# A change to a kernel

A Trainium2 kernel in raw Bass. Each change is traced through the code before it is run; then its result is given, and at the end why.

## The inputs

From the reference program:

~~~python
D_MODEL = 1024
BATCH = 1
SEQ = 256
DEPTH = 2
HEAD_DIM = 64
DIL_PATTERNS = ((128, 1), (512, 4), (2048, 16))
DIL_HEADS = 4
N_DIL_SUB = DIL_HEADS * len(DIL_PATTERNS)
DIL_QKV = N_DIL_SUB * HEAD_DIM
DIL_OUT = DIL_HEADS * HEAD_DIM
DIL_BLOCK = 64
WIN_HALF = 128
WIN_BLOCK = 128
WIN_Q = D_MODEL
WIN_Q_HEADS = WIN_Q // HEAD_DIM
WIN_KV_HEADS = 4
WIN_KV = WIN_KV_HEADS * HEAD_DIM
N_BRANCH = 2
SPLITS = (DIL_QKV, 2 * DIL_QKV, 3 * DIL_QKV,
          3 * DIL_QKV + WIN_Q, 3 * DIL_QKV + WIN_Q + WIN_KV, 3 * DIL_QKV + WIN_Q + 2 * WIN_KV)
IN_COLS = 3 * DIL_QKV + WIN_Q + 2 * WIN_KV + N_BRANCH * D_MODEL
N_EXPERTS = 16
CAPACITY_FACTOR = 2
D_EXPERT = 1024
RMS_EPS = 1e-6
NEG_INF = -1e30
N_MIXERS = 2
EPS = 1e-6
MEM_LEN = 256
MIX_WIDTH = D_MODEL
MEM_HEADS = 4
MEM_HEAD_DIM = 64
MEM_WIDTH = MEM_HEADS * MEM_HEAD_DIM
SEQ_WIDTH = MIX_WIDTH - MEM_WIDTH
A_HEAD_DIM = 64
A_HEADS = SEQ_WIDTH // A_HEAD_DIM
A_KV_RANK = 256
IDX_HEADS = 8
IDX_DIM = 64
Q_BLOCK = 128
def setup_inputs(seed=0):
    out = dict(first_inputs(seed))
    for name, value in second_inputs(seed + 1).items():
        if name != "x":
            out[name + "_2"] = value
    return out
def setup_inputs(seed=0):
    import zlib
    import numpy as np
    out = dict(_drawn_inputs(seed))
    spreads = {}
    factors = {'mem_norm_2': 8.0,
     'ffn_norm_2': 8.0,
     'a_kv_norm_2': 2.77,
     'b_conv_b_2': 9.134,
     'peer_u_2': 2.906,
     'b_d_skip_2': 3.565,
     'b_out_norm_2': 4.943}
    for name, (base, spread) in spreads.items():
        noise = np.random.default_rng([zlib.crc32(name.encode()), seed]).standard_normal(out[name].shape)
        drawn = base * np.exp(spread * noise) if base else spread * noise
        out[name] = __import__('jax').numpy.asarray(drawn.astype(out[name].dtype))
    for name, factor in factors.items():
        out[name] = (out[name] * factor).astype(out[name].dtype)
    return out
~~~

## The kernel

This version passes the check below. Parts that the changes do not touch are left out, as marked.

~~~python
from contextlib import ExitStack
import concourse.bass as bass
from concourse import mybir
F32 = mybir.dt.float32
U32 = mybir.dt.uint32
ALU = mybir.AluOpType
ACT = mybir.ActivationFunctionType
AX_X = mybir.AxisListType.X
P = 128
NEG = -1.0e30
LOW = -3.0e38
PF = {}
# ... lines 13 to 15 left out
    at = 0
# ... lines 17 to 19 left out
        PF[name] = (at, at + n)
        at += n
    PF["all"] = (0, at)
    at = 0
# ... lines 24 to 28 left out
    at = 0
# ... lines 30 to 55 left out
        self.e, self.done, self.at, self.n, self.in_order, self.met = e, done, at, 0, in_order, {}
    def wait_ge(self, sem, value):
        if value > self.met.get(id(sem), 0):
            self.met[id(sem)] = value
            self.e.wait_ge(sem, value)
    def did(self, inst, *names):
        inst.then_inc(self.done, 1)
        self.n += 1
        for name in names:
            self.at.put(name, self.done, self.n)
        if self.in_order:
            self.wait_ge(self.done, self.n)
# ... lines 68 to 75 left out
    def take(self, name):
        k = self.order.pop(0)
        before, self.held[k] = self.held.get(k), name
        self.order.append(k)
        return k, before
# ... lines 81 to 84 left out
def program(nc, I, out):
    ctx = ExitStack()
    with ctx:
# ... lines 88 to 92 left out
        HT = sb("HT", [P, 8, 256])
        wbuf = sb("wbuf", [P, 6, 4096])
        co = sb("co", [P, CO["all"][1]])
        pf = sb("pf", [P, PF["all"][1]])
        X = sb("X", [P, 2, 1024])
        sm = sb("sm", [P, 512])
        cbuf = sb("cbuf", [P, 2, 1536])
        ar = sb("ar", [P, 16384])
# ... lines 101 to 104 left out
        tensor_done, vector_done, scalar_done, pool_done = (sem(n) for n in (
            "tensor_done", "vector_done", "scalar_done", "pool_done"))
# ... lines 107 to 114 left out
        at = Marks()
# ... lines 116 to 127 left out
        def ps(job):
            return PS[place[job]]
# ... lines 130 to 140 left out
        part, rstd2 = small(4, 2), small(8, 2)
# ... lines 142 to 151 left out
        MT = arv(2048, 4096, "p (c t) -> p c t", c=8)
# ... lines 153 to 210 left out
        def win_units(l):
            mx = small(48, 32)
            us = []
            for kvp in range(2):
                for j in range(4):
                    for i in range(2):
# ... lines 217 to 221 left out
                        scores, soft, pv = [], [], []
# ... lines 223 to 251 left out
        wr = arv(13680, 13808, "p (c n) -> p c n", c=8)
# ... lines 253 to 285 left out
        def mem_units(p, l, QM, tiles):
            mx, nm, den = small(208, 8), small(216, 8), small(224, 8)
            us = []
            for hp in range(2):
                for i in range(tiles):
                    scores, soft, pv = [], [], []
# ... lines 292 to 310 left out
        def a_units():
            us = []
            for hp in range(6):
                for i in range(2):
                    w = 128 + 128 * i
                    scores, soft, pv = [], [], []
# ... lines 317 to 339 left out
        QT = arv(0, 4096, "p (c t) -> p c t", c=16)
# ... lines 341 to 346 left out
        SS = arv(4352, 4864, "p (c n) -> p c n", c=4)
# ... lines 348 to 368 left out
        bTM = cbuf[:, 0, 1024:1536].rearrange("p (k h n) -> p k h n", k=2, h=2)
        tb_b = [cbuf[:, 0, 256:768], cbuf[:, 0, 768:1280]]
        pb_b = [[bXD[:, i, 0:512], cbuf[:, 1, 1024:1536]] for i in range(2)]
# ... lines 372 to 378 stand in the diff
        def expert_rows(name, k):
            if name not in in_spare:
                return wtile(name)[:, k, :]
# ... lines 382 to 389 left out
        def sync_program(S):
            count, tiles = {}, Ring(6)
            def load_parts(name, src, nk, n):
                k, before = tiles.take(name)
                if before:
                    S.wait_ge(*at[f"{before}.used"])
# ... lines 396 to 401 left out
            def table(name, src, n, k, before):
                if before:
                    S.wait_ge(*at[f"{before}.used"])
                S.land(S.e.dma_start(cbuf[:, k, 0:n], src), table_landed[k], count, name)
            def row(name, key):
                a, b = PR[key]
                S.land(S.e.dma_start(gb, I["pr"][0:1, a:b].to_broadcast([P, b - a])), landed["row"], count, name)
# ... lines 409 to 438 left out
                    load(f"m{l}.wo{h}", I["w_out"][l], 512 * h, 8, 512)
            def expert_tiles(l):
                m = f"m{l}."
# ... lines 442 to 448 stand in the diff
                    in_spare[name] = k
                    a = 0
                    for piece in spare[k]:
# ... lines 452 to 465 left out
                for g in range(4):
                    gate_up(g)
                    if g == 1 and l:
                        S.wait_ge(*at["x1.xe3.1"])
                        S.land(S.e.dma_start(Y[:, :, :], I["mem_2"][0].rearrange("(i p) n -> p i n", p=P)),
# ... lines 471 to 477 left out
            for i in range(2):
                S.land(S.e.dma_start(X[:, i, :], I["x"][0, 128 * i:128 * i + 128, :]), landed["x"], count)
# ... lines 480 to 521 left out
            S.wait_ge(*at["p0.y1"])
# ... lines 523 to 543 left out
        def tensor_program(T):
            banks = Ring(8)
            def take(job, keep=False):
                k, before = banks.take(job)
                if before:
                    T.wait_ge(*at[f"{before}.out"])
                place[job] = k
                if keep:
                    banks.keep(k)
                return PS[k]
# ... lines 554 to 559 left out
            def tr(o, i):
                return T.e.transpose(o, i, ident[0:i.shape[0], 0:i.shape[0]])
# ... lines 562 to 572 left out
            def norm_of(p, i):
                T.wait_ge(*at[f"{p}.a{i}"])
                T.wait_ge(*at[f"{p}.b{i}"])
                for k in range(2):
                    b = take(f"{p}.t{i}{k}")
                    for n in range(4):
                        m = tr(b[:, 128 * n:128 * n + 128], Y[:, i, 512 * k + 128 * n:512 * k + 128 * n + 128])
                    T.did(m, f"{p}.t{i}{k}")
# ... lines 581 to 598 left out
            def tile(name):
                T.wait_ge(*at[name])
                return wtile(name)
            def attend(p, units, lag):
                opened = set()
                for k in range(len(units) + lag + 1):
                    if k < len(units):
                        banks = {}
                        for bi, c0, w, q, kk in units[k]["scores"]:
                            if bi not in banks:
                                banks[bi] = take(f"{p}.s{k}.{bi}")
                            left = sum(x[0] == bi and x[1] > c0 for x in units[k]["scores"])
# ... lines 611 to 614 left out
                    if 0 <= j < len(units):
                        T.wait_ge(*at[f"{p}.n{j}"])
                        blk = units[j]["blk"]
                        for c in range(0, len(blk), 4):
                            b = take(f"{p}.t{j}.{c}")
                            for n, a in enumerate(blk[c:c + 4]):
                                m = tr(b[:, 128 * n:128 * n + 128], units[j]["tb"][:, a:a + 128])
# ... lines 622 to 624 left out
                    if j >= 0 and units[j]["pv"]:
# ... lines 626 to 635 left out
                            a = 128 * (units[j]["ni"] * b + i0)
                            m = T.e.matmul(ps(job)[po:po + 64, c0:c0 + w], v, pb[pair][:, a:a + w],
                                           start=start, stop=stop, tile_position=(0, po))
# ... lines 639 to 651 stand in the diff
                for n, (job, w, kind, x, _, _) in enumerate(jobs):
                    v = tile(f"m{l}.w{w}")
                    done = [f"m{l}.w{w}.used"] if n + 1 == len(jobs) or jobs[n + 1][1] != w else []
                    if kind in "TE":
                        proj_T(f"m{l}.{job}", v, x, *done, rhs=HE if kind == "E" else HT)
# ... lines 657 to 661 left out
            def gates(l):
                for c in range(16):
                    v = tile(f"m{l}.w{8 + c // 4}")
                    b = take(f"m{l}.g{c}")
                    T.did(mm(b[:, 0:256], [(v[:, d, 128 * (c % 4):128 * (c % 4) + 128], HT[:, d, :]) for d in range(8)]),
                          f"m{l}.g{c}", *([f"m{l}.w{8 + c // 4}.used"] if c % 4 == 3 else []))
                    yield
            def mixer(l):
# ... lines 670 to 689 left out
                for j in TS4:
                    proj_T(f"{p}ya{j}", v, j, *([p + "wa.used"] if j == 6 else []), rhs=OAT)
                for m in range(4):
                    T.wait_ge(*at[f"{p}ob{m}.out"])
                for half in range(2):
# ... lines 695 to 701 stand in the diff
                    for h in range(4):
                        b = take(f"rel{q}.{h}")
                        T.did(mm(b[:, 0:511], [(rb[:, 4 * q + h:4 * q + h + 1].to_broadcast([32, 128]), oh)]), f"rel{q}.{h}")
                    yield
            def memory():
# ... lines 707 to 710 left out
                for l in range(2):
                    v = tile(f"mem.w{l}")
                    proj_T(f"mem.k{l}", v, 0)
                    for i in range(2):
                        proj_N(f"mem.v{l}{i}", v, i, 256, 256, *([f"mem.w{l}.used"] if i else []))
# ... lines 716 to 726 stand in the diff
                T.did(m, p + "rl")
                T.wait_ge(*at[p + "rl.out"])
                b = take(p + "rt", keep=True)
                for i in range(2):
                    m = tr(b[:, 16 * i:16 * i + 16], rtT[:, 128 * i:128 * i + 128])
                T.did(m, p + "rt")
                T.wait_ge(*at[p + "af"])
                for i in range(2):
                    m = tr(b[0:16, 128 + 128 * i:256 + 128 * i], af[:, i, :])
# ... lines 736 to 739 left out
                for i in range(2):
                    m = tr(b[:, 16 * i:16 * i + 16], mT[:, 128 * i:128 * i + 128])
# ... lines 742 to 815 left out
            def mix_a():
# ... lines 817 to 867 left out
                def halves(job, v, a, *names):
                    b = take(job)
                    for k, pairs in chunks(v, a, HT):
# ... lines 871 to 888 left out
            def prep_both():
                wo = [tile(f"ma.wo{half}") for half in range(2)]
                def out_product(half, i, chunks):
                    job = f"ma.r{half}{i}"
                    if 6 in chunks:
                        take(job)
                    for c in chunks:
                        T.wait_ge(*at["mm.o.out" if c > 5 else f"ma.os{c // 2}.out"])
                        m = T.e.matmul(ps(job)[:, :], aOT[:, c, 128 * i:128 * i + 128], wo[half][:, c, :],
                                       start=(c == 6), stop=(c == 5))
                    if 5 in chunks:
                        T.did(m, job, *([f"ma.wo{half}.used"] if i else []))
# ... lines 901 to 921 stand in the diff
                    yield
            def route(l, i, q):
                p = f"rt{l}{i}{q}"
                T.wait_ge(*at[f"keys{l}"])
                for name in ([f"p1{i}.q{q}.out"] if l else [f"p0.q{4 * q}.out", f"p0.q{4 * q + 2}.out"] if q > 1 else
                             [f"p0.w{q}{i}.out"]):
                    T.wait_ge(*at[name])
                b = take(p)
                for k in range(4):
                    m = mm(b[:, 128 * k:128 * k + 128], [(QT[:, 4 * q + k, 128 * i:128 * i + 128], KS[l][:, k % 2, :])])
# ... lines 932 to 934 left out
            def turn_tile(p, src, n):
                for c in range(0, n, 4):
                    b = take(f"{p}.t{c}")
                    for k in range(min(4, n - c)):
                        m = tr(b[:, 128 * k:128 * k + 128], src[:, 128 * (c + k):128 * (c + k) + 128])
                    T.did(m, f"{p}.t{c}")
            def chunks_tile(job, i, v, c0, n, *names):
                b = take(job)
                for k in range(n):
                    m = mm(b[:, 128 * k:128 * k + 128],
                           [(v[:, c, c0 + 128 * k:c0 + 128 * k + 128], HT[:, c, 128 * i:128 * i + 128]) for c in range(8)])
                T.did(m, job, *names)
            def mix_b(i):
                p = f"b{i}."
                Hi = [HT[:, c, 128 * i:128 * i + 128] for c in range(8)]
# ... lines 950 to 1055 left out
            def stage(l, i, after, side, rate):
                acc = [take(f"acc{l}{i}.{n}", keep=True) for n in range(2)]
                routed[0] = False
                for q in range(4):
                    nxt = route(l, i, q + 1) if q < 3 else iter(()) if after is None else route(l, after, 0)
# ... lines 1061 to 1075 left out
                    drain(nxt)
# ... lines 1077 to 1092 left out
        def vector_program(V):
            def copy(o, i, *names):
                V.did(V.e.tensor_copy(o, i), *names)
            def tt(o, a, b, op, *names):
                V.did(V.e.tensor_tensor(o, a, b, op), *names)
            def ts(o, i, s1, s2, op0, op1, *names):
                if op1 is None:
                    V.did(V.e.tensor_scalar(o, i, s1, None, op0), *names)
                else:
                    V.did(V.e.tensor_scalar(o, i, s1, s2, op0, op1), *names)
            def stt(o, i, s, i1, op0, op1, *names):
                V.did(V.e.scalar_tensor_tensor(out=o, in0=i, scalar=s, in1=i1, op0=op0, op1=op1), *names)
# ... lines 1105 to 1119 left out
            def scaled(p, i, src=X):
                V.wait_ge(*at[f"{p}.r{i}"])
                ts(half_of(Y, i, 0), half_of(src, i, 0), rstd2[:, i:i + 1], None, ALU.mult, None, f"{p}.a{i}")
            def gained_part(p, gname, i, k):
                job, g0 = f"{p}.t{i}{k}", PF[gname][0] + 4 * k
                V.wait_ge(*at[job])
                tt(HT[:, 4 * k:4 * k + 4, 128 * i:128 * i + 128], ps(job)[:, :].rearrange("p (k t) -> p k t", k=4),
                   pf[:, g0:g0 + 4].unsqueeze(2).to_broadcast([P, 4, 128]), ALU.mult, job + ".out")
# ... lines 1128 to 1139 left out
            def square(p, i, h):
                x = half_of(X, i, h)
                V.did(V.e.tensor_tensor_reduce(arv(15104, 15616), x, x, 1.0, 0.0, ALU.mult, ALU.add, sums[:, i, h:h + 1]),
                      f"{p}.ss{i}{h}")
# ... lines 1144 to 1151 left out
            def attend(p, units, lag, nt, after=None):
                for k in range(len(units) + lag + 1):
                    yield
                    if k < len(units):
# ... lines 1156 to 1174 left out
                        if "sink" in u:
                            stt(u["nm"], u["m"], -1.0, u["nsink"], ALU.mult, ALU.min, f"{p}.nm{k}")
                        else:
                            ts(u["nm"], u["m"], -1.0, None, ALU.mult, None, f"{p}.nm{k}")
                    if 0 <= k - 1 < len(units):
# ... lines 1180 to 1182 left out
                        for gi, g in enumerate(u["soft"]):
                            a0, n = g["cols"][0], 128 * len(u["blk"]) // len(u["soft"])
                            ts(u["tb"][:, a0:a0 + n], u["tb"][:, a0:a0 + n], g["den"], None, ALU.mult, None,
                               *([f"{p}.n{k - 1}"] if gi + 1 == len(u["soft"]) else []))
                    j = k - lag
                    if 0 <= j < len(units):
                        u, nb = units[j], len(units[j]["blk"])
                        for c in range(0, nb, 4):
                            if (j + c // 4) % 2 == 0:
                                job, m = f"{p}.t{j}.{c}", min(4, nb - c)
                                V.wait_ge(*at[job])
                                if u["before"] >= 0:
                                    V.wait_ge(*at[f"{p}.pv{u['before']}"])
# ... lines 1196 to 1202 stand in the diff
                        x = half_of(X, i, half)
                        tt(x, x, ps(f"{p}r{half}{i}")[:, :], ALU.add, f"{p}r{half}{i}.out")
                        if (half, i) == (1, 0):
                            mean_a(nxt, 0)
# ... lines 1207 to 1218 stand in the diff
                        evac(f"m{l}.{job}", dst, scale)
                    yield
            def gates(l):
                for c in range(16):
                    job = f"m{l}.g{c}"
                    V.wait_ge(*at[job])
                    ts(GT[:, c, :], ps(job)[:, 0:256], gain(f"bgate{l}", c), None, ALU.add, None, job + ".out")
                    yield
            def mixer(l):
# ... lines 1228 to 1230 left out
                ts(ns_win, B(f"sink{l}"), -1.0, None, ALU.mult, None)
# ... lines 1232 to 1257 left out
                for n, j in enumerate(TS4):
# ... lines 1259 to 1262 left out
                    tt(MT[:, j:j + 2, :], MT[:, j:j + 2, :], tmp, ALU.add, f"{p}mt{n}")
                residual(p, f"x{l}", f"norm_ffn{l}")
# ... lines 1265 to 1282 left out
            def experts(l, extra):
                p = f"x{l}."
                m1, s1 = small(16, 2), small(18, 2)
                V.wait_ge(*at[p + "rl"])
                copy(rtT, ps(p + "rl")[0:16, 0:256], p + "rl.out")
# ... lines 1288 to 1294 stand in the diff
                    ts(af[:, i, :], af[:, i, :], s1[:, i:i + 1], None, ALU.mult, None, *([p + "af"] if i else []))
                V.wait_ge(*at[p + "afT"])
                copy(aT, b[0:16, 128:384], p + "rt.out")
# ... lines 1298 to 1302 left out
                ts(mT, src, 0.0, None, ALU.is_lt, None, p + "mT")
# ... lines 1304 to 1307 left out
                stt(ky, b[:, 64:96].rearrange("p (i n) -> p i n", i=2), 1.0, mk, ALU.add, ALU.mult, p + "mk.out")
                ts(ky, ky, 1.0, None, ALU.subtract, None)
                for e0, e1 in ((0, 4), (4, 16)):
                    for i in range(2):
                        tt(PA[:, i, 32 * e0:32 * e1].rearrange("p (e c) -> p e c", c=32),
                           C("iota").unsqueeze(1).to_broadcast([P, e1 - e0, 32]),
                           ky[:, i, e0:e1].unsqueeze(2).to_broadcast([P, e1 - e0, 32]), ALU.is_equal,
                           *([f"{p}pa{min(e0, 1)}"] if i else []))
                def pick(g, k):
                    job, g0 = f"{p}xe{g}.{k}", PF[f"norm_ffn{l}"][0] + 4 * k
                    V.wait_ge(*at[job])
                    tt(XE[:, g, 4 * k:4 * k + 4, :], ps(job)[:, :].rearrange("p (c n) -> p c n", c=4),
                       pf[:, g0:g0 + 4].unsqueeze(2).to_broadcast([P, 4, 128]), ALU.mult, job + ".out")
                pick(0, 0)
                pick(0, 1)
                V.wait_ge(*at[f"{p}g0.w5.used"])
# ... lines 1324 to 1381 left out
            def mix_a():
# ... lines 1383 to 1386 left out
                def index_sum(i):
                    w = 128 + 128 * i
                    for h in range(8):
                        V.wait_ge(*at[f"ma.rl{i}.{h}.out"])
# ... lines 1391 to 1396 left out
                for i in range(2):
                    stt(aCK[:, i, :], aCK[:, i, :], rstd2[:, i:i + 1], B("kvn"), ALU.mult, ALU.mult, *(["ma.ck"] if i else []))
# ... lines 1399 to 1402 left out
                for i in range(2):
# ... lines 1404 to 1411 left out
                    ts(aSC[:, i, 0:w], src, -2.0e38, NEG, ALU.is_ge, ALU.mult)
# ... lines 1413 to 1422 left out
            def prep_both():
                def add(half, i):
                    V.wait_ge(*at[f"ma.r{half}{i}"])
                    x = half_of(X, i, half)
                    tt(x, x, ps(f"ma.r{half}{i}")[:, :], ALU.add, f"ma.r{half}{i}.out")
# ... lines 1428 to 1445 stand in the diff
                scaled("p0", 1)
                route_head(1)
                gi = GA[:, 0, 0:32].rearrange("p (h n) -> p h n", h=2)
                tt(gi, BS, BS[:, :, 0:1].to_broadcast([P, 2, 16]), ALU.subtract, "rt000.gi")
                gate_row(1)
                gates_of("rt000", gi)
            def route_head(h):
                p = "rt000"
                for c in (2 * h, 2 * h + 1):
                    top16(TS[:, c, :], TIU[:, c, :], SS[:, c, :], R2[:, 0:128])
                copy(TIF[:, 2 * h:2 * h + 2], TIU[:, 2 * h:2 * h + 2], *([p + ".ss"] if h else []))
                tt(CA[:, h].rearrange("p (a b) -> p a b", a=16), TS[:, 2 * h, :].unsqueeze(2).to_broadcast([P, 16, 16]),
                   TS[:, 2 * h + 1, :].unsqueeze(1).to_broadcast([P, 16, 16]), ALU.add)
                top16(BS[:, h, :], PO[:, h, :], CA[:, h, :], R2[:, 0:256])
                ts(PQ[:, 0, h], PO[:, h], 4, None, ALU.logical_shift_right, None)
                ts(PQ[:, 1, h], PO[:, h], 15, None, ALU.bitwise_and, None)
                copy(PQF[:, :, h], PQ[:, :, h])
                io = C("iota")[:, 0:16].unsqueeze(1).to_broadcast([P, 16, 16])
                e3 = EQ[:, 256 * h:256 * h + 256].rearrange("p (k a) -> p k a", k=16)
                for n in range(2):
                    tt(e3, PQF[:, n, h].unsqueeze(2).to_broadcast([P, 16, 16]), io, ALU.is_equal)
                    tt(e3, e3, TIF[:, 2 * h + n].unsqueeze(1).to_broadcast([P, 16, 16]), ALU.mult)
                    red(I12[:, n, h], e3, ALU.add)
# ... lines 1469 to 1477 stand in the diff
                m = small(424, 1)
                V.wait_ge(*at[f"{p}.sq"])
                ts(m, m, 1.0 / n, 1e-6, ALU.mult, ALU.add, f"{p}.ms")
            def rstd_row(p):
# ... lines 1482 to 1486 left out
                ts(z, z, -0.5, 1.5, ALU.mult, ALU.add)
                tt(y, y, z, ALU.mult, f"{p}.r")
                return y
            def turn_tile(p, i, gname, n):
                for c in range(0, n, 4):
                    m, job = min(4, n - c), f"{p}.t{c}"
                    g0 = PF[gname][0] + c
                    V.wait_ge(*at[job])
                    tt(HT[:, c:c + m, 128 * i:128 * i + 128],
                       ps(job)[:, 0:128 * m].rearrange("p (k t) -> p k t", k=m),
                       pf[:, g0:g0 + m].unsqueeze(2).to_broadcast([P, m, 128]), ALU.mult, job + ".out")
            def norm_tile(p, i, gname):
# ... lines 1499 to 1503 left out
                turn_tile(p, i, gname, 8)
# ... lines 1505 to 1519 left out
            def mix_b(i):
# ... lines 1521 to 1612 left out
                for half in range(2):
                    yield
                    V.wait_ge(*at[f"{p}r{half}"])
# ... lines 1616 to 1677 left out
            def stage(l, i, after, side, rate):
                routed[0] = False
                for q in range(4):
                    nxt = route(l, i, q + 1) if q < 3 else iter(()) if after is None else route(l, after, 0)
# ... lines 1682 to 1692 left out
                    drain(nxt)
# ... lines 1694 to 1734 left out
        def scalar_program(A):
            count = {}
            def copy(o, i, *names):
                A.did(A.e.copy(o, i), *names)
            def act(o, i, f, *names, **kw):
                A.did(A.e.activation(o, i, f, **kw), *names)
            def square(p, i, h, src=X):
                act(junk, half_of(src, i, h), ACT.Square, f"{p}.ss{i}{h}", accum_out=sums[:, i, h:h + 1])
            def scaled(p, i, src=X):
                A.wait_ge(*at[f"{p}.r{i}"])
                act(half_of(Y, i, 1), half_of(src, i, 1), ACT.Copy, f"{p}.b{i}", scale=rstd2[:, i:i + 1])
# ... lines 1746 to 1750 left out
            def gained_part(p, gname, i, k):
                job = f"{p}.t{i}{k}"
                A.wait_ge(*at[job])
                for n in range(4):
                    act(HT[:, 4 * k + n, 128 * i:128 * i + 128], ps(job)[:, 128 * n:128 * n + 128], ACT.Copy,
                        *([job + ".out"] if n == 3 else []), scale=gain(gname, 4 * k + n))
            def norm(p, gname, ready, src=X, halves=HALVES):
                for i, h in halves:
                    A.wait_ge(*at[ready(i, h)])
# ... lines 1760 to 1770 stand in the diff
                act(small(511, 1), rstd2[:, 1:2], ACT.Exp)
            def evac(job, dst, scale=1.0):
                A.wait_ge(*at[job])
                src = ps(job)[:, 0:512] if len(dst.shape) == 3 else ps(job)[:, 0:dst.shape[1]]
                src = two(src) if len(dst.shape) == 3 else src
                if scale == 1.0:
                    copy(dst, src, job + ".out")
                else:
                    act(dst, src, ACT.Copy, job + ".out", scale=scale)
            def attend(p, units, lag, nt, after=None):
                for k in range(len(units) + lag + 1):
                    yield
                    if k < len(units):
# ... lines 1784 to 1787 left out
                        for gi, g in enumerate(u["soft"]):
# ... lines 1789 to 1791 left out
                            if tab is None:
                                act(u["tb"][:, a0:a0 + n], ps(f"{p}.s{k}.{bi}")[:, c0:c0 + n], ACT.Exp,
                                    f"{p}.s{k}.{bi}.out", *names, bias=g["nm"], accum_out=g["den"])
                            else:
                                act(u["tb"][:, a0:a0 + n], u["tb"][:, a0:a0 + n], ACT.Exp, *names,
                                    bias=g["nm"], accum_out=g["den"])
                    j = k - lag
                    if 0 <= j < len(units):
                        u, nb = units[j], len(units[j]["blk"])
                        for c in range(0, nb, 4):
                            if (j + c // 4) % 2:
                                job, m = f"{p}.t{j}.{c}", min(4, nb - c)
                                A.wait_ge(*at[job])
                                if u["before"] >= 0:
                                    A.wait_ge(*at[f"{p}.pv{u['before']}"])
# ... lines 1807 to 1861 left out
            def experts(l, extra):
                p = f"x{l}."
                norm_ffn(f"x{l}", lambda i, h: f"m{l}.r{h}{i}.out")
                m1, s1 = small(16, 2), small(18, 2)
# ... lines 1866 to 1872 stand in the diff
                    for n in range(4):
                        c = 4 * k + n
                        act(XE[:, g, c, :], ps(job)[:, 128 * n:128 * n + 128], ACT.Copy,
                            *([job + ".out"] if n == 3 else []), scale=gain(f"norm_ffn{l}", c))
# ... lines 1877 to 1897 left out
            def row_sums():
                for i, h in HALVES:
                    A.wait_ge(*at[f"x1.y3.{i}{h}.out"])
                    square("fin.x", i, h)
                    A.wait_ge(*at[f"fin.y{i}{h}"])
                    act(junk, half_of(Y, i, h), ACT.Square, *([f"fin.ss{i}"] if h else []), accum_out=small(428 + 2 * i + h, 1))
            def mix_a():
# ... lines 1905 to 1914 left out
                for i in range(2):
                    for h in range(8):
                        A.wait_ge(*at[f"ma.rl{i}.{h}"])
# ... lines 1918 to 1947 left out
                        next(side, None)
            def prep_both():
                for half in range(2):
# ... lines 1951 to 1980 stand in the diff
                act(junk, src, ACT.Square, f"{p}.sq", accum_out=small(424, 1))
            def root_row(p):
                A.wait_ge(*at[f"{p}.ms"])
                act(small(425, 1), small(424, 1), ACT.Sqrt, f"{p}.sr")
            def norm_tile(p, i, before):
                A.wait_ge(*at[before])
                square_row(p, X[:, i, :], Y[:, i, :])
# ... lines 1988 to 1991 left out
                act(Y[:, i, :], X[:, i, :], ACT.Copy, f"{p}.y", scale=small(425, 1))
                yield
            def mix_b(i):
                p = f"b{i}."
                def raw(c, n):
                    A.wait_ge(*at[f"{p}x{c}"])
                    A.wait_ge(*at[p + "xr"])
                    copy(bXR[:, c:c + n, 3:131], ps(f"{p}x{c}")[:, 0:128 * n].rearrange("p (k t) -> p k t", k=n), f"{p}x{c}.out")
# ... lines 2000 to 2009 left out
                act(b_u2, b_u2, ACT.Ln, p + "u3", bias=1.0)
# ... lines 2011 to 2039 left out
                for hp in range(1, 9):
                    if hp < 7:
# ... lines 2042 to 2046 left out
                        for n in range(2):
                            h = 2 * hq + n
                            if i == 1:
                                act(bEE[:, k, n, 0:128], ps(f"{p}e{hq}")[:, 128 * n:128 * n + 128], ACT.Exp,
                                    *([f"{p}e{hq}.out"] if n else []), bias=b_eb[:, h:h + 1])
                        for n in range(2):
                            h = 2 * hq + n
                            act(bEE[:, k, n, 128:256], bTM[:, k, n, :], ACT.Exp, *([f"{p}ex{hq}"] if n else []),
                                bias=b_nac[:, h:h + 1])
                    yield
                A.wait_ge(*at[p + "tr"])
# ... lines 2058 to 2062 left out
                act(Y[:, i, 0:768], bTR, ACT.Copy, p + "y", scale=small(425, 1))
# ... lines 2064 to 2066 left out
            def route(l, i, q):
                p = f"rt{l}{i}{q}"
                yield
                A.wait_ge(*at[p])
                before = {(0, 0, 0): None, (0, 1, 0): "rt003", (1, 0, 0): "rt013", (1, 1, 0): "rt103"}.get(
# ... lines 2072 to 2078 stand in the diff
                A.wait_ge(*at[p + ".gi"])
                act(gi, gi, ACT.Exp, p + ".ge")
                for _ in range(4):
                    yield
            routed = [True]
            def prep_tile(i):
                yield from norm_tile(f"p1{i}", i, f"b{i}.r1.out")
                yield
                for j in range(4):
# ... lines 2088 to 2090 left out
                    copy(QT[:, 4 * j:4 * j + 4, 128 * i:128 * i + 128], ps(job)[:, :].rearrange("p (k t) -> p k t", k=4),
# ... lines 2092 to 2096 left out
            def stage(l, i, after, side, rate):
                before = {(0, 1): "00", (1, 0): "01", (1, 1): "10"}
                routed[0] = False
                for q in range(4):
                    nxt = route(l, i, q + 1) if q < 3 else iter(()) if after is None else route(l, after, 0)
                    routed[0] = q == 3 and after is None
                    for j in range(32 * q, 32 * q + 32):
# ... lines 2104 to 2111 left out
                        elif (l, i) in before:
                            A.wait_ge(*at[f"dm{before[l, i]}.{124 + j}"])
# ... lines 2114 to 2120 left out
                    drain(nxt)
# ... lines 2122 to 2150 left out
        def pool_program(G):
# ... lines 2152 to 2159 left out
            def gather(l, i):
                for j in range(128):
# ... lines 2162 to 2166 left out
                    k, before = rows.take(name)
                    G.wait_ge(*at[f"{before}.used"])
# ... lines 2169 to 2183 left out
            for x in range(24):
# ... lines 2185 to 2188 left out
                    if x > 3:
                        G.wait_ge(*at[f"ma.bm{x - 4}.used"])
# ... lines 2191 to 2204 left out
        at.counting = False
# ... lines 2206 to 2264 left out
def _arrays(inputs):
# ... lines 2266 to 2301 left out
    pf = [col(g["norm_mix"][0]), col(g["norm_mix"][1]), col(g["norm_ffn"][0]), col(g["norm_ffn"][1]),
# ... lines 2303 to 2321 left out
    arrays, I = {}, {}
    for name, v in _arrays(inputs).items():
        arrays[f"in_{name}"] = v
        I[name] = nc.dram_tensor(f"in_{name}", v.shape, mybir.dt.from_np(v.dtype), kind="ExternalInput").ap()
# ... lines 2326 to 2329 left out
~~~

## The check

Each version is built for the chip and then run in the instruction-level simulator with its race detector on. The run must end, and the outputs must be finite and agree with the reference within bounds. A version can fail by a data race, a semaphore race, a deadlock, NaN or inf, wrong values, a read of memory that it has not written, or a refusal by the build. The simulator fills memory that was never written with NaN and refuses most reads of bytes that still belong to an earlier tile.

## Change 1, to the kernel above

~~~diff
--- before.py
+++ after.py
@@ -372,7 +372,7 @@
         bQM = cbuf[:, 0, 0:256].rearrange("p (c t) -> p c t", c=2)
         b_dt, b_da, b_nac, b_u1, b_u2, b_ng = (small(256 + 12 * k, 12) for k in range(6))
         b_eb = small(412, 12)
-        LATER = {3: 8, 8: 10, 14: 12, 20: 14}
+        LATER = {8: 8, 12: 10, 18: 12, 24: 14}
         def rows_of(name):
             k = place[name]
             return wbuf[:, shape["row_tiles"][k // 2], 2048 * (k % 2):2048 * (k % 2) + 2048]
@@ -442,7 +442,7 @@
                 aside = {("g", 2): (0, (m + "win.pv7", m + "ya0.out")),
                          ("g", 5): (1, (m + "cw2.used", m + "cw3.used", m + "wb1.used")),
                          ("g", 6): (2, (m + "win.pv7", m + "mt3")),
-                         ("u", 1): (3, (f"x{l}.rl",))}
+                         ("u", 1): (3, (f"x{l}.rl", f"x{l}.ss11"))}
                 def load_spare(name, W, c, k, before):
                     for b in before:
                         S.wait_ge(*at[b])
@@ -639,13 +639,22 @@
                         T.did(m, *(f"{p}.pv{pair}" for pair in pairs), *units[j]["close"])
                         for job in units[j]["close"]:
                             release(job)
-            def residual(p, lhs, made):
+            def raw(p, i, k, before):
+                T.wait_ge(*at[before])
+                b = take(f"{p}.t{i}{k}")
+                for n in range(4):
+                    m = tr(b[:, 128 * n:128 * n + 128], X[:, i, 512 * k + 128 * n:512 * k + 128 * n + 128])
+                T.did(m, f"{p}.t{i}{k}")
+            def residual(p, lhs, made, nxt):
                 for half in range(2):
                     v = tile(f"{p}wo{half}")
                     for i in range(2):
                         b = take(f"{p}r{half}{i}")
                         for c in range(8):
                             T.wait_ge(*at[made[c]])
+                            if (half, i, c) == (1, 1, 4):
+                                for x, k in ((0, 0), (0, 1), (1, 0)):
+                                    raw(nxt, x, k, f"{p}r{k}{x}.out")
                             m = T.e.matmul(b[:, :], lhs[:, c, 128 * i:128 * i + 128], v[:, c, :], start=(c == 0), stop=(c == 7))
                         T.did(m, f"{p}r{half}{i}", *([f"{p}wo{half}.used"] if i else []))
             def project(l, jobs):
@@ -695,7 +704,7 @@
                     v = tile(f"{p}wb{half}")
                     for j in (0, 2):
                         proj_T(f"{p}yb{4 * half + j}", v, j, *([f"{p}wb{half}.used"] if j else []), rhs=OBT)
-                residual(p, MT, [f"{p}mt{c // 2}" for c in range(8)])
+                residual(p, MT, [f"{p}mt{c // 2}" for c in range(8)], f"x{l}")
             def rel_tables():
                 T.wait_ge(*at["rel.in"])
                 for q in range(3):
@@ -716,11 +725,11 @@
                     yield
             def experts(l, extra):
                 p = f"x{l}."
+                T.wait_ge(*at[p + "wrg"])
+                b = take(p + "rl")
                 for i in range(2):
-                    norm_of(f"x{l}", i)
-                    if i == 0:
-                        T.wait_ge(*at[p + "wr"])
-                        b = take(p + "rl")
+                    if i:
+                        raw(f"x{l}", 1, 1, f"m{l}.r11.out")
                     for k in range(2):
                         T.wait_ge(*at[f"x{l}.t{i}{k}.out"])
                     m = mm(b[0:16, 128 * i:128 * i + 128], [(wr[:, c, :], HT[:, c, 128 * i:128 * i + 128]) for c in range(8)])
@@ -901,21 +910,29 @@
                 def queries(j, i):
                     for k in range(2):
                         T.wait_ge(*at[f"p0.t{i}{k}.out"])
-                    chunks_tile(f"p0.w{j}{i}", i, tile(f"p0.wq{j}"), 0, 4, *([f"p0.wq{j}.used"] if i else []))
+                    chunks_tile(f"p0.w{j}{i}", i, tile(f"p0.wq{j}"), 0, 4)
                 out_product(0, 0, (6, 7, 0, 1, 2, 3, 4, 5))
-                out_product(1, 0, (6, 7, 0, 1, 2, 3, 4, 5))
-                out_product(0, 1, (6, 7, 0, 1, 2, 3, 4, 5))
-                norm_of("p0", 0)
+                out_product(1, 0, (6, 7, 0, 1))
+                raw("p0", 0, 0, "ma.r00.out")
+                out_product(1, 0, (2, 3, 4, 5))
+                out_product(0, 1, (6, 7))
+                raw("p0", 0, 1, "ma.r10.out")
+                out_product(0, 1, (0,))
                 queries(0, 0)
-                out_product(1, 1, (6, 7))
+                out_product(0, 1, (1, 2))
                 drain(route(0, 0, 0))
-                out_product(1, 1, (0, 1, 2, 3, 4, 5))
+                out_product(0, 1, (3, 4, 5))
+                out_product(1, 1, (6, 7, 0, 1, 2, 3, 4, 5))
                 queries(1, 0)
-                norm_of("p0", 1)
-                queries(0, 1)
-                queries(1, 1)
+                for k in range(2):
+                    raw("p0", 1, k, f"ma.r{k}1.out")
             def later_queries():
-                for n in range(21):
+                for n in range(26):
+                    if n in (1, 4):
+                        j = n // 4
+                        for k in range(2):
+                            T.wait_ge(*at[f"p0.t1{k}.out"])
+                        chunks_tile(f"p0.w{j}1", 1, tile(f"p0.wq{j}"), 0, 4, f"p0.wq{j}.used")
                     if n in LATER:
                         c = LATER[n]
                         proj_T(f"p0.q{c}", tile(f"p0.wq{c // 4}"), c % 4, *([f"p0.wq{c // 4}.used"] if c % 4 else []))
@@ -1196,7 +1213,14 @@
                                 copy(turned_to(u, c, m), ps(job)[:, 0:128 * m].rearrange("p (k n) -> p k n", k=m), job + ".out")
                     if j >= 1 and after is not None:
                         after(j - 1)
+            def untouched(p, i, k):
+                job = f"{p}.t{i}{k}"
+                V.wait_ge(*at[job])
+                copy(HT[:, 4 * k:4 * k + 4, 128 * i:128 * i + 128], ps(job)[:, :].rearrange("p (k t) -> p k t", k=4),
+                     job + ".out")
             def residual(p, nxt, gname):
+                V.wait_ge(*at[nxt + ".wr"])
+                tt(wr, wr, pf[:, PF[gname][0]:PF[gname][0] + 8].unsqueeze(2).to_broadcast([P, 8, 16]), ALU.mult, nxt + ".wrg")
                 for half in range(2):
                     for i in range(2):
                         V.wait_ge(*at[f"{p}r{half}{i}"])
@@ -1207,12 +1231,9 @@
                             mean_b(nxt, 0)
                             mean_a(nxt, 1)
                             scaled(nxt, 0)
-                gained_part(nxt, gname, 0, 0)
+                            untouched(nxt, 1, 0)
+                untouched(nxt, 1, 1)
                 mean_b(nxt, 1)
-                gained_part(nxt, gname, 0, 1)
-                scaled(nxt, 1)
-                for k in range(2):
-                    gained_part(nxt, gname, 1, k)
             def projected(l, jobs):
                 for n, (job, _, _, _, dst, scale) in enumerate(jobs):
                     if n % 2:
@@ -1288,7 +1309,9 @@
                 V.wait_ge(*at[p + "rt"])
                 b = ps(p + "rt")
                 red(m1, b[:, 0:32].rearrange("p (i n) -> p i n", i=2), ALU.max)
-                ts(m1, m1, -1.0, None, ALU.mult, None, p + "nm1")
+                V.wait_ge(*at[f"x{l}.r1"])
+                stt(m1, m1, -1.0, rstd2, ALU.mult, ALU.mult, p + "nm1")
+                scaled(f"x{l}", 1)
                 V.wait_ge(*at[p + "ex"])
                 recip(s1, s1)
                 for i in range(2):
@@ -1428,18 +1451,18 @@
                 def gate_row(i):
                     V.wait_ge(*at["row.ffn20"])
                     V.wait_ge(*at[f"p0.b{i}"])
-                    V.wait_ge(*at[f"p0.t{i}1"])
                     tt(Y[:, i, :], Y[:, i, :], gb, ALU.mult, f"p0.y{i}")
                 add(0, 0)
+                gained_part("p0", "ffn20", 0, 0)
                 add(1, 0)
                 mean_a("p0", 0)
                 mean_b("p0", 0)
+                gained_part("p0", "ffn20", 0, 1)
                 scaled("p0", 0)
-                add(0, 1)
-                gained_part("p0", "ffn20", 0, 0)
                 gate_row(0)
                 V.wait_ge(*at["rt000.out"])
                 route_head(0)
+                add(0, 1)
                 add(1, 1)
                 mean_a("p0", 1)
                 mean_b("p0", 1)
@@ -1469,9 +1492,9 @@
                 stt(I12[:, 0, h], I12[:, 0, h], 128.0, I12[:, 1, h], ALU.mult, ALU.add)
                 ts(IX[:, 0, 16 * h:16 * h + 16], I12[:, 0, h], 0.0, None, ALU.add, None, f"{p}.ix{h}")
             def later_queries():
-                for n in range(21):
-                    if n in (8, 20):
-                        c = LATER[n]
+                for n in range(26):
+                    if n - 1 in (12, 24):
+                        c = LATER[n - 1]
                         evac(f"p0.q{c}", QT[:, c:c + 2, :])
                     yield
             def mean_row(p, n):
@@ -1760,11 +1783,18 @@
                     square(p, i, h, src)
                 scaled(p, 1, src)
                 gained_part(p, gname, 0, 1)
+            def untouched(p, i, k):
+                job = f"{p}.t{i}{k}"
+                A.wait_ge(*at[job])
+                copy(HT[:, 4 * k:4 * k + 4, 128 * i:128 * i + 128], ps(job)[:, :].rearrange("p (k t) -> p k t", k=4),
+                     job + ".out")
             def norm_ffn(p, ready):
                 for i, h in ((0, 0), (1, 0), (0, 1)):
                     A.wait_ge(*at[ready(i, h)])
                     square(p, i, h)
                 scaled(p, 0)
+                for k in range(2):
+                    untouched(p, 0, k)
                 A.wait_ge(*at[ready(1, 1)])
                 square(p, 1, 1)
                 scaled(p, 1)
@@ -1866,7 +1896,7 @@
                 A.wait_ge(*at[p + "nm1"])
                 for i in range(2):
                     act(af[:, i, :], ps(p + "rt")[:, 16 * i:16 * i + 16], ACT.Exp, *([p + "ex"] if i else []),
-                        bias=m1[:, i:i + 1], accum_out=s1[:, i:i + 1])
+                        bias=m1[:, i:i + 1], scale=rstd2[:, i:i + 1], accum_out=s1[:, i:i + 1])
                 def pick(g, k):
                     job = f"{p}xe{g}.{k}"
                     A.wait_ge(*at[job])
@@ -1951,30 +1981,28 @@
                     A.wait_ge(*at[f"ma.r{half}0.out"])
                     square("p0", 0, half)
                 scaled("p0", 0)
-                gained_part("p0", "ffn20", 0, 1)
-                A.wait_ge(*at["ma.r01.out"])
-                square("p0", 1, 0)
-                def queries(j, i):
-                    A.wait_ge(*at[f"p0.w{j}{i}"])
-                    copy(QT[:, 4 * j:4 * j + 4, 128 * i:128 * i + 128],
-                         ps(f"p0.w{j}{i}")[:, :].rearrange("p (k t) -> p k t", k=4), f"p0.w{j}{i}.out")
                 queries(0, 0)
                 steps = route(0, 0, 0)
                 next(steps)
                 next(steps)
-                A.wait_ge(*at["ma.r11.out"])
-                square("p0", 1, 1)
+                for half in range(2):
+                    A.wait_ge(*at[f"ma.r{half}1.out"])
+                    square("p0", 1, half)
                 scaled("p0", 1)
                 queries(1, 0)
                 for k in range(2):
                     gained_part("p0", "ffn20", 1, k)
                 drain(steps)
-                for j in range(2):
-                    queries(j, 1)
+            def queries(j, i):
+                A.wait_ge(*at[f"p0.w{j}{i}"])
+                copy(QT[:, 4 * j:4 * j + 4, 128 * i:128 * i + 128],
+                     ps(f"p0.w{j}{i}")[:, :].rearrange("p (k t) -> p k t", k=4), f"p0.w{j}{i}.out")
             def later_queries():
-                for n in range(21):
-                    if n in (3, 14):
-                        c = LATER[n]
+                for n in range(26):
+                    if n in (2, 5):
+                        queries(n // 5, 1)
+                    if n - 1 in (8, 18):
+                        c = LATER[n - 1]
                         evac(f"p0.q{c}", QT[:, c:c + 2, :])
                     yield
             def square_row(p, src, junk):
@@ -2072,7 +2100,12 @@
                     (l, i, q), f"rt{l}{i}{q - 1}")
                 if before:
                     A.wait_ge(*at[before + ".ss"])
-                copy(SS, ps(p)[:, :].rearrange("p (k n) -> p k n", k=4), p + ".out")
+                scores = ps(p)[:, :].rearrange("p (k n) -> p k n", k=4)
+                if l:
+                    copy(SS, scores, p + ".out")
+                else:
+                    A.wait_ge(*at[f"p0.r{i}"])
+                    act(SS, scores, ACT.Copy, p + ".out", scale=rstd2[:, i:i + 1])
                 for _ in range(8):
                     yield
                 gi = GA[:, i, 32 * q:32 * q + 32].rearrange("p (h n) -> p h n", h=2)
~~~

### Trace

1. Hunks in diff order.
- `LATER`: keys 3, 8, 14, 20 become 8, 12, 18, 24.
- `aside`: spare 3 for ("u",1) also waits `x{l}.ss11`.
- Tensor `raw`, `residual`: transposes of X itself; three are issued inside job r11 at c=4.
- Tensor mixer: passes `f"x{l}"`.
- Tensor experts: waits `wrg`, takes the `rl` bank first, issues t11 in the loop.
- Tensor prep_both, later_queries: order changed; w01 and w11 move to n=1 and n=4, with the `wq` used marks.
- Vector `untouched`, `residual`: multiplies `wr` by the gain; copies t10 and t11 to HT.
- Vector experts: m1 times -rstd2; `scaled` of tile 1 moves here.
- Vector prep_both, later_queries: the t{i}1 wait is dropped; order changed; evacuations at n=13 and n=25.
- Scalar `norm_ffn`, experts, prep_both, later_queries, route: HT copies, Exp scale, order, queries at n=2 and n=5, scores times rstd2 for l=0.

2. Is the router still the same function? HT now holds raw X transposed. `tt(wr, wr, pf[...8].unsqueeze(2)..., "wrg")` puts gain chunk c on `wr[:, c, :]`, shape [P,8,16] against a broadcast [P,8,16]. Logits lack only rstd of the token. After the turn to `rt`, tokens lie on partitions, and Exp uses `scale=rstd2[:, i:i+1]` with bias `-m1*rstd2`. ScalarE computes func(scale*in+bias), as the Trainium skill's ScalarE page says. rstd is positive, so the raw maximum stays the maximum. The softmax equals the old one apart from rounding.

3. Is p0 the same? HT tile 0 is gained by Vector, tile 1 by Scalar, both from raw transposes. Queries are products without a printed bias, copied to QT. `act(SS, scores, ACT.Copy, scale=rstd2[:, i:i+1])` restores rstd for l=0 on every q, w and later q jobs alike. For l=1 the plain copy remains, and `prep_tile` feeds it from `norm_tile`. Token rows are the partitions of the score bank (lhsT is QT of tile i), so a [P,1] scale fits. Is rstd2 still alive in stage(0,1)? The printed row norms (`norm_tile`, `mix_b`) use small(424) and small(425), not small(8,2); no printed line overwrites columns 8 and 9 there.

4. Dropped waits: `norm_of` waited for a{i} and b{i}, which also protected the later reads of Y by the xe matmuls. Now a0 and a1 precede `pa0` and `pa1` on Vector. b0 precedes Scalar's t00.out, awaited by Tensor. b1 precedes Scalar's `ex`; Vector waits `ex` and then marks `af`; Tensor runs `T.wait_ge(*at[p + "af"])` before transposing `af`. That line orders both halves of Y before the xe jobs.

5. Gate row: the dropped `p0.t{i}1` wait guarded transposes that read Y while it was multiplied in place. p0's transposes now read X. `V.wait_ge(*at[f"p0.b{i}"])` still covers Scalar's half.

6. WAR on HT: may `untouched` overwrite HT while projections or gates still read it? Both copiers wait for x{l}.t jobs, which Tensor issues after every gate and projection. MATMULs start and complete in program order by the TensorE page, so those reads are over.

7. Layer residual, run by hand. Tensor: r00, r01, r10, then r11 with c=0..3, wait `mt2` at c=4, then raw (0,0) after r00.out, (0,1) after r10.out, (1,0) after r01.out. Vector adds r00, r01, r10 without needing r11, so Tensor advances. Then c=4..7 and r11 is done. Vector adds r11, mean_b 0, and mean_a 1 needs ss11. Scalar: squares 00, 10, 01, scaled 0 (needs r0, from mean_b 0), untouched t00 and t01, then r11.out and square 11. mean_a 1 proceeds; Vector copies t10, then waits t11. Tensor: rl for i=0 needs only Scalar's t00.out and t01.out, then raw (1,1) needs r11.out. t11 follows, then mean_b 1, r1, and Scalar's scaled 1. No cycle.

8. Banks there: r00, r01, r10, r11, t00, t01, t10, rl are eight takes; t11 comes back to r00's bank, whose .out was already awaited. r11's open sum is three takes old at most when interrupted, in its own bank, so no `first_mm` clears it. t00 to t10 displace yb jobs; mt0 to mt3 were all awaited by r00's c loop.

9. `wr` on Vector: it waits `nxt + ".wr"`, the name Tensor used before (`p + "wr"`). Could the sync load itself wait on something past this point, such as `wo1.used`? r11 now depends on r00.out, which depends on `wr`. The load's line is left out, so this cannot be settled; no printed line makes that cycle. Tensor waits `wrg`, so it reads only gained weights.

10. Spare 3: old `rl` implied Scalar's squares. Now `x{l}.ss11` is added, the exact name `square` marks, and the last square of the norm. Closed.

11. prep_both by hand. Tensor: r00; r10 with chunks 6,7,0,1; t00 after r00.out; rest of r10; r01 opened; t01 after r10.out; chunk 0; w00 after t00.out and t01.out; chunks 1,2; rt000; rest of r01; r11; w10; t10 and t11. Vector: add 00, gain t00, add 10, mean_a and mean_b (Scalar squares of tile 0 need only r00.out and r10.out), gain t01, scaled, gate_row, rt000.out, route_head, add 01, add 11, means. Scalar: w00 copied, then the second `next(steps)` copies rt000, then squares of tile 1, scaled 1, w10, gains t10 and t11, then the Exp that waits `.gi`. Each wait points to work already reachable.
Banks: eleven takes; w10 returns to r00, t10 to r10, t11 to t00, all evacuated. r01 stays open over three takes.

12. later_queries trips. Tensor n=1: j=1//4=0; n=4: j=1. Scalar n=2: 2//5=0; n=5: 1. Tensor q8 at n=8, Scalar 9; q10 at 12, Vector 13; q12 at 18, Scalar 19; q14 at 24, Vector 25, inside range(26). The t1k.out waits at n=1 come before every HT tile 1 read. `queries` is now a sibling of `prep_both`, defined before it is called.

13. Timing of side steps: route(0,0,2) on Tensor waits q8.out and q10.out, now due four or five steps later; row tiles may wait for `wq0.used`, now marked at n=4 at the latest for w11. Stage's stepping (rate) and the pool's ring setup are left out, so a self-wait cannot be read off. n=24 in a 128-trip stage leaves room even at one step per two trips (24 < 32, 12 < 16), and the marks are early.

14. Legality: the stt takes [P,2] SBUF operands in fp32; Exp scale and bias are [P,1]; `untouched` reads PSUM on Vector and Scalar, both allowed.

15. Weighing: data flow, bank reuse and orders close in the printed lines. The riskiest access is the xe read of tile 1's Scalar half of Y, closed by the `af` wait. A hang through the unseen stepping, row tiles or `wr` load is the residual risk. The forecast is a pass.

Verdict before the run: it passes the check (chance of passing: 75 in 100).

### Result

The version passed the check. It also gave the right result on a Trainium2 chip.

## Why change 1 passed

A near version failed with a data race:

~~~text
RaceCondition: Single-core race (core 0)
WRITE(ar) without proper synchronization with prior op WRITE(ar) which is Activation instruction #82, but this WRITE is only synchronized with Activation instructions through #81. The current op is SDMA packets on HWDGE queue of SP (qSPDynamicHW) engines 0,1,2,3,4,5,6,7,8,9,10,11,12,13,14,15 (#45 on engine 0).
Prior Instruction I-3060 : ACT Activation wait:S[vector_done]>=225 out=[dt.float32@ar_set+14592:[[16384, 128], [1, 512]], dt.float32@sm_set+3:[[512, 128], [1, 1]]] in=[dt.float32@X_set+1536:[[2048, 128], [1, 512]], 0, 1, 0] func=ActivationFunctionType.Square  update:S[scalar_done]++1
[cut]
~~~

From that version to this one:

~~~diff
--- before.py
+++ after.py
@@ -443,5 +443,5 @@
                          ("g", 5): (1, (m + "cw2.used", m + "cw3.used", m + "wb1.used")),
                          ("g", 6): (2, (m + "win.pv7", m + "mt3")),
-                         ("u", 1): (3, (f"x{l}.rl",))}
+                         ("u", 1): (3, (f"x{l}.rl", f"x{l}.ss11"))}
                 def load_spare(name, W, c, k, before):
                     for b in before:
~~~

The easiest place to break was the load into spare 3, where Scalar's squares dump their junk.

In the kernel before the change, `x{l}.rl` implied the last square. `norm_of` waited for `a1` and `b1`, which need `r1`, and `r1` needs `ss11`. The change removes that chain. Tensor's `raw(f"x{l}", 1, 1, f"m{l}.r11.out")` needs only the added row, and Vector runs `untouched(nxt, 1, 1)` before `mean_b(nxt, 1)`. So `rl` can finish while Scalar's `square(p, 1, 1)` still runs. Its sum's mark, `x{l}.ss11`, is now named in `("u", 1): (3, (f"x{l}.rl", f"x{l}.ss11"))`.

The near version differs only by lacking that name. Its message has an SP DMA writing `ar` against Activation #82, ordered only through #81. I-3060 is a Square reading `X_set+1536`, which is the second half of tile 1, and writing 512 columns at `ar_set+14592` plus a sum at `sm_set+3`: exactly this square. The DMA's tile name is not in the message, and the columns of spare 3 are not printed. But only the wait of spare 3's `u1` load differs, and with `ss11` in it the race is gone. The rule, that a write must be ordered after an earlier write to the same bytes, comes from the message.

The trace in hindsight. Step 10 decided it: it names `ss11` as replacing the order that the old `rl` gave, but does not follow the new `rl` to show the loss.

Step 7 is false: "Vector adds r11, mean_b 0, and mean_a 1 needs ss11". `mean_b(nxt, 0)`, `mean_a(nxt, 1)` and `untouched(nxt, 1, 0)` stand under `(half, i) == (1, 0)`, before r11 is added. Scalar's `square(p, 1, 1)` waits for `r11.out`, so a wait for `ss11` there would hang. Its "Vector copies t10" after r11 is likewise out of order. By that false order the added wait would be redundant.

Step 15 names Y as riskiest; the near run shows `ar`. Steps 9 and 13 rested on left-out lines; the pass settles their hang doubts. Step 13 also has its marks wrong: `wq0.used` is marked at n=1 with w01, and n=4 marks `wq1.used` with w11. Its "four or five steps later" fits Tensor's products, while `q8.out` moves six steps on Scalar (3 to 9) and `q10.out` five on Vector (8 to 13).

To carry over. When a change makes an instruction stop depending on a norm's result, check every load that used that instruction's mark as its only proof that the norm's scratch writes were finished.
